# A change to a kernel

A Trainium2 kernel in Tile for eight cores. Each change is traced through the code before it is run; then its result is given, and at the end why.

## The inputs

From the reference program:

~~~python
D_MODEL = 1024
BATCH = 1
SEQ = 1024
DEPTH = 1
N_META = 16
GRID_W = 64
NA_WIN_ROWS = 8
NA_WIN_COLS = 16
NA_HEADS = 8
NA_HEAD_DIM = 64
NA_WIDTH = NA_HEADS * NA_HEAD_DIM
GLA_HEADS = 4
GLA_DK = 64
GLA_DV = 128
GLA_KW = GLA_HEADS * GLA_DK
GLA_VW = GLA_HEADS * GLA_DV
GLA_GATE_RANK = 16
GLA_GATE_TAU = 16.0
GLA_CHUNK = 64
MIX_WIDTH = NA_WIDTH + GLA_VW
IN_COLS = 3 * NA_WIDTH + 2 * GLA_KW + 2 * GLA_VW + 2 * GLA_GATE_RANK
D_FF = 2816
CONV_W = 3
RMS_EPS = 1e-6
kernel_name = 'hybrid_na_gla_convffn_encoder'
_drawn_inputs = setup_float32
def setup_float32(seed: int = 0) -> dict:
    key = jax.random.key(0)
    ks = jax.random.split(key, 20)
    f32 = jnp.float32
    def nrm(k, shape, scale):
        return jax.random.normal(k, shape, f32) * scale
    def gain(k, shape):
        return 1.0 + 0.1 * jax.random.normal(k, shape, f32)
    return {
        'x': nrm(ks[0], (BATCH, SEQ, D_MODEL), 1.0),
        'meta_tokens': nrm(ks[1], (N_META, D_MODEL), 1.0),
        'norm_mix_pre': gain(ks[2], (DEPTH, D_MODEL)),
        'w_in': nrm(ks[3], (DEPTH, D_MODEL, IN_COLS), D_MODEL ** -0.5),
        'na_rel_bias': nrm(ks[4], (DEPTH, NA_HEADS, 2 * NA_WIN_ROWS - 1, 2 * NA_WIN_COLS - 1), 0.5),
        'na_out_gain': gain(ks[5], (DEPTH, NA_WIDTH)),
        'gla_gate_up_fwd': nrm(ks[6], (DEPTH, GLA_GATE_RANK, GLA_KW), GLA_GATE_RANK ** -0.5),
        'gla_gate_bias_fwd': nrm(ks[7], (DEPTH, GLA_KW), 0.5),
        'gla_gate_up_bwd': nrm(ks[8], (DEPTH, GLA_GATE_RANK, GLA_KW), GLA_GATE_RANK ** -0.5),
        'gla_gate_bias_bwd': nrm(ks[9], (DEPTH, GLA_KW), 0.5),
        'gla_out_gain': gain(ks[10], (DEPTH, GLA_DV)),
        'w_o': nrm(ks[11], (DEPTH, MIX_WIDTH, D_MODEL), MIX_WIDTH ** -0.5),
        'norm_mix_post': gain(ks[12], (DEPTH, D_MODEL)),
        'norm_ffn_pre': gain(ks[13], (DEPTH, D_MODEL)),
        'w_ffn_in': nrm(ks[14], (DEPTH, D_MODEL, 2 * D_FF), D_MODEL ** -0.5),
        'ffn_conv_w': nrm(ks[15], (DEPTH, CONV_W, 2 * D_FF), CONV_W ** -0.5),
        'ffn_conv_b': nrm(ks[16], (DEPTH, 2 * D_FF), 0.02),
        'w_ffn_out': nrm(ks[17], (DEPTH, D_FF, D_MODEL), D_FF ** -0.5),
        'norm_ffn_post': gain(ks[18], (DEPTH, D_MODEL)),
    }
def setup_float32(seed=0):
    import zlib
    import numpy as np
    out = dict(_drawn_inputs(seed))
    spreads = {}
    factors = {'ffn_conv_b': 3.481}
    for name, (base, spread) in spreads.items():
        noise = np.random.default_rng([zlib.crc32(name.encode()), seed]).standard_normal(out[name].shape)
        drawn = base * np.exp(spread * noise) if base else spread * noise
        out[name] = __import__('jax').numpy.asarray(drawn.astype(out[name].dtype))
    for name, factor in factors.items():
        out[name] = (out[name] * factor).astype(out[name].dtype)
    return out
def setup_inputs():
    return {k: jnp.asarray(v).astype(jnp.bfloat16) for k, v in setup_float32(0).items()}
~~~

## The kernel

This version passes the check below. Parts that the changes do not touch are left out, as marked.

~~~python
import numpy as np
import ml_dtypes
from concourse import mybir
import concourse.bass as bass
from concourse.libnrt import ArmIdentity
from concourse.replica_groups import get_dma_mask_from_physical
BF = mybir.dt.bfloat16
F32 = mybir.dt.float32
U8 = mybir.dt.uint8
A = mybir.ActivationFunctionType
OP = mybir.AluOpType
AX = mybir.AxisListType
RANKS = ("core_a", "core_b", "hbm")
PAIRS = ("core_a", "core_b")
EPS = 1e-6
NEG = -1e30
LNEXP = "natural_log_exp_and_others"
ALL = [list(range(8))]
def input_shard_spec():
    return {
        "na_rel_bias": (None, RANKS, None, None),
        "gla_gate_up_fwd": (None, None, PAIRS),
        "gla_gate_bias_fwd": (None, PAIRS),
        "gla_gate_up_bwd": (None, None, PAIRS),
        "gla_gate_bias_bwd": (None, PAIRS),
    }
def _constants():
    c = np.zeros((128, 256), np.float32)
    c[:, 0:128] = np.eye(128)
    c[64:128, 128:192] = np.eye(64)
    c[64:128, 192:256] = np.eye(64)
    return c.astype(ml_dtypes.bfloat16)
def _halo_pick():
    h = np.zeros((16, 8, 2), np.float32)
    for r in range(8):
        h[r, r, 0] = 1.0
        h[8 + r, r, 1] = 1.0
    return h.reshape(16, 16).astype(ml_dtypes.bfloat16)
def _upper():
    m = np.zeros((128, 8, 64), np.uint8)
    for p in range(128):
        m[p, :, : p % 64] = 1
    return m.reshape(128, 512)
def kernel(tc, ins, outs):
    nc = tc.nc
    V, S, G, PE, SP = nc.vector, nc.scalar, nc.gpsimd, nc.tensor, nc.sync
    PS = bass.MemoryType.PSUM
    SYNC = mybir.DependencyInfo(mybir.DependencyClass.Sync, mybir.DependencyReason.DATA)
# ... lines 49 to 55 left out
    def apx(a, pattern):
        return bass.AP(a.tensor, a.offset, [list(a.ap[0])] + pattern)
    keep = tc.alloc_tile_pool(name="keep", bufs=1)
    psp = tc.alloc_tile_pool(name="psp", bufs=1, space=PS)
    xp = tc.alloc_tile_pool(name="xp", bufs=1, side="right")
    dram = tc.alloc_tile_pool(name="dr", bufs=1, space=bass.MemoryType.DRAM)
    att = tc.alloc_tile_pool(name="att", bufs=1)
    def big(shape=(128, 512), dt=F32, name="big"):
        return psp.tile(list(shape), dt, name=name, tag="big", bufs=3)
    def sps(name="S"):
        return psp.tile([128, 512], F32, name=name, tag="S", bufs=2)
    def trp(shape, dt=BF, name="trp"):
        return psp.tile(list(shape), dt, name=name, tag="tr", bufs=2)
    def sm(shape, dt=F32, name="sm"):
        return psp.tile(list(shape), dt, name=name, tag="sm", bufs=1)
    ET = mybir.EngineType
# ... lines 72 to 76 left out
    cst = keep.tile([128, 256], BF, name="cst")
    xt = [xp.tile([128, 1024], BF, name=f"xt{t}", tag="xt", bufs=6) for t in range(8)]
    mt = xp.tile([16, 1024], BF, name="mt")
    wA = xp.tile([128, 8, 512], BF, name="wA")
    stA = xp.tile([8, 128], BF, name="stA")
    stB = xp.tile([73, 128], BF, name="stB")
    stC = xp.tile([128, 128], BF, name="stC")
    S.dma_start(out=stA[:], in_=ins["norm_mix_pre"][0].rearrange("(a b) -> a b", b=128))
    S.dma_start(out=cst[:], in_=cst_d[:, :])
    S.dma_start(out=xt[0][:], in_=x[0:128, :])
    S.dma_start(out=mt[:], in_=meta[:, :])
    S.preload_act_table_set(LNEXP)
    ident = cst[:, 0:128]
    dup = cst[64:128, 128:256]
# ... lines 91 to 104 left out
    ones = keep.tile([128, 512], BF, name="ones")
    V.memset(ones[:], 1.0)
    eps = keep.tile([128, 1], F32, name="eps")
    V.memset(eps[:], EPS)
    one = keep.tile([128, 1], F32, name="one")
    V.memset(one[:], 1.0)
    rrow = att.tile([1, 512], BF, name="rrow", tag="rr", bufs=1)
    V.memset(rrow[:], 0.0)
    up = att.tile([33, 128], BF, name="up")
# ... lines 114 to 116 left out
    tp = att.tile([16, 482], BF, name="tp")
    ta = att.tile([16, 3, 23, 32], BF, name="ta")
    V.memset(ta[:], 0.0)
    cand = xp.tile([16, 1024], BF, name="cand")
    V.memset(cand[:], 0.0)
    uT = xp.tile([128, 8, 1040], BF, name="uT")
    fA = att.tile([128, 1088], BF, name="fA")
    fB = att.tile([128, 1088], BF, name="fB")
    fC = att.tile([128, 1088], BF, name="fC")
    fG = att.tile([128, 1088], BF, name="fG")
    qn = att.tile([64, 4, 16, 16], BF, name="qn")
    for f_ in (fA, fB, fC):
        V.memset(f_[:, 0:48], 0.0)
    zT = att.tile([33, 2 + 17 * 66], BF, name="zT")
# ... lines 131 to 135 left out
    sg = att.tile([128, 2], F32, name="sg")
# ... lines 137 to 140 left out
    Dm = att.tile([128, 64, 17], F32, name="Dm")
    V.memset(Dm[:, :, 0:1], 0.0)
    Tr = att.tile([128, 64, 17], F32, name="Tr")
    V.memset(Tr[:, :, 0:1], 0.0)
    Pt = [att.tile([128, 512], BF, name=f"P{i}") for i in range(3)]
    for i in range(3):
        V.memset(Pt[i][:, 400:512], 0.0)
    pay = att.tile([128, 8, 130], BF, name="pay")
    gpay = att.tile([128, 8, 130], BF, name="gpay")
    V.memset(pay[:, 7, 129:130], 0.0)
    V.memset(gpay[64:128, 7, 129:130], 0.0)
    At = att.tile([128, 9, 128], BF, name="At")
    V.memset(At[:], 0.0)
    rst = att.tile([128, 9, 66], BF, name="rst")
    V.memset(rst[:], 1.0)
    V.memset(rst[:, :, 0:1], 0.0)
    R = att.tile([128, 512], BF, name="R", tag="rr", bufs=1)
# ... lines 158 to 173 left out
    ball = att.tile([128, 2, 3, 12, 32], BF, name="ball")
    def sel(o, i, pat, base, cm):
        G.affine_select(o, i, pattern=pat, compare_op=OP.is_ge, fill=NEG, base=base, channel_multiplier=cm)
    def win(off):
        a_ = tp[:, off:off + 1]
        return bass.AP(a_.tensor, a_.offset, [list(a_.ap[0]), [31, 15], [1, 32]])
# ... lines 180 to 186 left out
    xo = xp.tile([128, 1024], BF, name="xo")
    pick = xp.tile([16, 2], BF, name="pick")
# ... lines 189 to 193 left out
    upm = att.tile([128, 512], U8, name="upm")
    G.dma_start(out=upm[:], in_=up_d[:, :])
    wo = keep.tile([128, 8, 1024], BF, name="wo")
    tav = ta[:]
    for rb in range(2):
        for ir in range(8):
            src = bass.AP(tav.tensor, tav.offset + 32 * (11 - 4 * rb - ir), [list(tav.ap[0]), [736, 3], [1, 384]])
            SP.dma_start(out=ball[16 * ir:16 * ir + 16, rb].rearrange("p t a b -> p t (a b)"), in_=src)
    for q in range(2):
        SP.dma_start(out=wo[0:64, 4 * q:4 * q + 4, :], in_=w_o[256 * q:256 * q + 256, :].rearrange("(s p) n -> p s n", p=64))
        SP.dma_start(out=wo[64:128, 4 * q:4 * q + 4, :], in_=w_o[512 + 256 * q:768 + 256 * q, :].rearrange("(s p) n -> p s n", p=64))
    gpost = keep.tile([128, 1024], BF, name="gpost")
    gp = ins["norm_ffn_post"][0]
    G.dma_start(out=gpost[:], in_=bass.AP(gp.tensor, gp.offset, [[0, 128], [1, 1024]]))
    NKEEP = 7
    wf = [keep.tile([128, 8, 2, 256], BF, name=f"wf{g}") if g < NKEEP else None for g in range(11)]
    def load_wf(g):
        for hf in range(2):
            SP.dma_start(out=wf[g][:, :, hf, :], in_=w_fi[:, :, 2816 * hf + 256 * g:2816 * hf + 256 * g + 256])
    load_wf(0)
    def row_masks(rb):
        lo, hi = (79, -80) if rb == 0 else (15, -16)
        b_ = ball[:, rb]
        sel(b_[:, :, 0:4, :], b_[:, :, 0:4, :], [[0, 3], [16, 4], [0, 32]], lo, -1)
        sel(b_[:, :, 8:12, :], b_[:, :, 8:12, :], [[0, 3], [-16, 4], [0, 32]], hi, 1)
    for g in range(1, 4):
        load_wf(g)
    def load_wf_half(g, hf):
        return SP.dma_start(out=wf[g][:, :, hf, :], in_=w_fi[:, :, 2816 * hf + 256 * g:2816 * hf + 256 * g + 256])
    vec = keep.tile([128, 73], F32, name="vec")
    vecC = keep.tile([128, 128], F32, name="vecC")
    gpre = keep.tile([128, 8], BF, name="gpre")
    gpre8 = keep.tile([128, 8], BF, name="gpre8")
    g_mix, g_fpre, g_wo = 0, 8, 16
    def col(i):
        return vec[:, i:i + 1]
    gbias = vec[:, 72:73]
    def tap(i, b):
        r = 44 * i + b
        return vecC[:, r:r + 1] if r < 128 else vec[:, 68 + r - 128:69 + r - 128]
    rs = {}
    def warm(n, nm="w"):
        ps = big(name="warm" + nm)
        for i in range(n):
            PE.matmul(ps[:], lhsT=ones[:, 0:128], rhs=ones[:], start=(i == 0), stop=(i == n - 1))
    ss = xp.tile([128, 9], F32, name="ss")
    V.memset(ss[:, 0:1], 0.0)
    def squares(tile_, p, c):
        junk = xp.tile([128, 1024], BF, name="junk", tag="junk", bufs=1)
        S.activation(junk[0:p, :], tile_[0:p, :], A.Square, accum_out=ss[0:p, c:c + 1])
    def rstds(a, b):
        S.activation(ss[:, a:b], ss[:, a:b], A.Ln, bias=eps[:, 0:1], scale=1.0 / 1024)
        S.activation(ss[:, a:b], ss[:, a:b], A.Exp, scale=-0.5)
    def scaled(tile_, p, c):
        xs = xp.tile([128, 1024], BF, name="xs", tag="xs", bufs=2)
        V.tensor_scalar(xs[0:p, :], tile_[0:p, :], ss[0:p, c:c + 1], None, OP.mult)
        return xs
    def flip(src, p):
        ps = trp([128, 8, 128], BF, "xtp")
        for kk in range(8):
            PE.transpose(ps[:, kk, 0:p], src[0:p, 128 * kk:128 * kk + 128], ident[0:p, 0:p])
        return ps
    def flipped(ps, p, c0):
        V.tensor_copy(uT[:, :, c0:c0 + p], ps[:, :, 0:p])
    def scale_w(c0, w, g_=None):
        V.tensor_tensor(wA[:, :, c0:c0 + w], wA[:, :, c0:c0 + w], apx((g_ or gpre)[:], [[1, 8], [0, w]]), OP.mult)
    def rstd_diag():
        d = []
        for t in range(4):
            dg = xp.tile([128, 128], BF, name="dg", tag="dg", bufs=4)
            V.tensor_scalar(dg[:], ident, ss[:, t + 1:t + 2], None, OP.mult)
            d.append(dg)
        return d
    def rstd_cols(d):
        ps = big(name="Rp")
        for t in range(4):
            PE.matmul(ps[:, 128 * t:128 * t + 128], lhsT=ones[:, 0:128], rhs=d[t][:], start=True, stop=True)
        S.activation(R[:], ps[:], A.Copy)
    def proj(h, b, mid=None):
        c0, d0 = 16 + 512 * h, 64 + 512 * h
        ps = big(name=f"pj{b}")
        for k in range(8):
            if k == 4 and mid:
                mid()
            PE.matmul(ps[:], lhsT=wA[:, k, 128 * b:128 * b + 128], rhs=uT[:, k, c0:c0 + 512], start=(k == 0), stop=(k == 7))
        return ps
    def proj_out(h, b, ps):
        d0 = 64 + 512 * h
        d = slice(d0, d0 + 512)
        if b == 0:
            zo = zv[0:32, 1 + 8 * h:9 + 8 * h, 1:65]
            if h == 0:
                V.tensor_tensor(fG[:, d], ps[:], R[:], OP.mult)
                G.tensor_copy(zo, fG[0:32, d].rearrange("p (n j) -> p n j", j=64))
            else:
                S.activation(zo, ps[0:32, :].rearrange("p (n j) -> p n j", j=64), A.Copy)
                S.activation(fG[64:128, d], ps[64:128, :], A.Copy)
            G.tensor_scalar(fG[64:128, d], fG[64:128, d], -80.0, None, OP.max)
        elif b == 1:
            if h == 0:
                V.tensor_tensor(fA[:, d], ps[:], R[:], OP.mult)
            else:
                S.activation(fA[:, d], ps[:], A.Copy)
            G.tensor_copy(qn[:, :, 8 * h:8 * h + 8, :].rearrange("p b r c -> p r b c"), fA[0:64, d].rearrange("p (r b c) -> p r b c", b=4, c=16))
        else:
            f_ = fB if b == 2 else fC
            if h == 0:
                V.tensor_tensor(f_[:, d], ps[:], R[:], OP.mult)
            elif b == 2:
                V.tensor_copy(f_[:, d], ps[:])
            else:
                S.activation(f_[:, d], ps[:], A.Copy)
    def proj_meta():
        ps = sm([128, 4, 16], name="pjm")
        for b in range(4):
            for k in range(8):
                PE.matmul(ps[:, b, :], lhsT=wA[:, k, 128 * b:128 * b + 128], rhs=uT[:, k, 0:16], start=(k == 0), stop=(k == 7))
        d = slice(48, 64)
        S.activation(zv[0:32, 0, 49:65], ps[0:32, 0, :], A.Copy)
        S.activation(fA[:, d], ps[:, 1, :], A.Copy)
        S.activation(fB[:, d], ps[:, 2, :], A.Copy)
        S.activation(fC[:, d], ps[:, 3, :], A.Copy)
        S.activation(fG[64:128, d], ps[64:128, 0, :], A.Copy)
        G.tensor_scalar(fG[64:128, d], fG[64:128, d], -80.0, None, OP.max)
    eT = att.tile([128, 17], F32, name="eT")
    q1 = att.tile([128, 17, 64], BF, name="q1")
    k1 = att.tile([128, 17, 64], BF, name="k1")
    k1f = k1[:].rearrange("p n j -> p (n j)")
    vt = att.tile([128, 9, 64], BF, name="vt")
    kt = att.tile([128, 9, 128], BF, name="kt")
    def pr(n):
        return (8, 64) if n == 0 else ((n - 1) // 2, 64 * ((n - 1) % 2))
    gt = {}
    HN = ((0, 9), (9, 17))
    def gp_(name, dt=F32):
        return att.tile([128, 9 * 66], dt, name=name, tag="gp" if dt == F32 else "gpb" + name, bufs=3 if dt == F32 else 1)
    def gates_mm(h):
        n0, n1 = HN[h]
        mn, sp = gp_("mn"), gp_("sp")
        gt[h] = [mn, sp, 66 * (n1 - n0)]
        pre = []
        for a, b in ((n0, n0 + 5 - h), (n0 + 5 - h, n1)):
            a0, a1 = 66 * a, 66 * b
            o = slice(a0 - 66 * n0, a1 - 66 * n0)
            ps = sps("pre")
            PE.matmul(ps[0:64, 0:a1 - a0], lhsT=up[:, 0:64], rhs=zT[:, 1 + a0:1 + a1], start=True, stop=True)
            PE.matmul(ps[64:128, 0:a1 - a0], lhsT=up[:, 64:128], rhs=zT[:, a0:a1], start=True, stop=True)
            pre.append((ps[:, 0:a1 - a0], o))
        gt[h].append(pre)
    def gates_abs(h):
        mn, sp, w, pre = gt[h]
        (pa, oa), (pb, ob) = pre
        S.activation(sp[:, oa], pa, A.Abs, bias=gbias)
        V.tensor_scalar(mn[:, ob], pb, gbias, 0.0, OP.add, OP.min)
        S.activation(sp[:, ob], pb, A.Abs, bias=gbias)
        V.tensor_scalar(mn[:, oa], pa, gbias, 0.0, OP.add, OP.min)
        S.activation(sp[:, 0:w], sp[:, 0:w], A.Exp, scale=-1.0)
        S.activation(sp[:, 0:w], sp[:, 0:w], A.Ln, bias=one[:, 0:1])
    def gates_scan(h):
        mn, sp, w, pre = gt[h]
        (V if h == 0 else G).tensor_tensor(mn[:, 0:w], mn[:, 0:w], sp[:, 0:w], OP.subtract)
        X = gp_("X")
        V.tensor_tensor_scan(X[:, 0:w], rst[:].rearrange("p n j -> p (n j)")[:, 0:w], mn[:, 0:w], 0.0, OP.mult, OP.add)
        gt[h] = X[:, 0:w].rearrange("p (n j) -> p n j", j=66)
    def gates_exp_k(h):
        n0, n1 = HN[h]
        S.activation(k1[:, n0:n1, :], gt[h][:, :, 1:65], A.Exp, scale=sg[:, 1:2])
    def gates_exp_q(h):
        n0, n1 = HN[h]
        S.activation(eT[:, n0:n1], gt[h][:, :, 65], A.Exp, scale=1.0 / 16)
        S.activation(q1[:, n0:n1, :], gt[h][:, :, 1:65], A.Exp, scale=sg[:, 0:1])
    def dup_qk(h):
        work = []
        p0 = sm([128, 2, 64], name="dup0") if h == 0 else None
        a, b = ((1, 9), (9, 17))[h]
        for i, (dst, src) in enumerate(((k1, fB), (q1, fA))):
            if h == 0:
                PE.matmul(p0[:, i, :], lhsT=dup, rhs=src[64:128, 0:64], start=True, stop=True)
                work.append((dst[:, 0, :], p0[:, i, :]))
            ps = trp([128, 512], F32, "dupp") if h == 0 else big(name="dupp")
            PE.matmul(ps[:], lhsT=dup, rhs=src[64:128, 64 * a:64 * b], start=True, stop=True)
            work.append((dst[:, a:b, :], ps[:].rearrange("p (n j) -> p n j", j=64)))
        yield
        for i, (d_, p_) in enumerate(work):
            if 2 * i == len(work):
                yield
            V.tensor_tensor(d_, p_, d_, OP.mult)
    def bigb(shape, name):
        return psp.tile(list(shape), BF, name=name, tag="big", bufs=3)
    def token_major_v(h):
        ps = bigb([128, 5, 64], "vtp")
        for s in range(4):
            c = 64 + 128 * (4 * h + s)
            PE.transpose(ps[:, s, :], fC[64:128, c:c + 128], ident[64:128, 64:128])
        if h == 0:
            PE.transpose(ps[64:128, 4, :], fC[64:128, 0:64], ident[64:128, 64:128])
        yield
        if h == 0:
            V.tensor_copy(vt[64:128, 8, :], ps[64:128, 4, :])
        V.tensor_copy(vt[:, 4 * h:4 * h + 4, :], ps[:, 0:4, :])
    def token_major_k(h):
        ps = bigb([128, 5, 128], "ktp")
        for s in range(4):
            c = 64 + 128 * (4 * h + s)
            PE.transpose(ps[:, s, :], k1f[:, c:c + 128], ident)
        if h == 0:
            PE.transpose(ps[0:64, 4, :], k1f[:, 0:64], ident)
        yield
        if h == 0:
            V.tensor_copy(kt[64:128, 8, :], ps[0:64, 4, :])
        V.tensor_copy(kt[:, 4 * h:4 * h + 4, :], ps[:, 0:4, :])
    def scores(h):
        pf, pb = big((128, 4, 64), name="Af"), big((128, 4, 64), name="Ab")
        for n in range(1 + 8 * h, 9 + 8 * h):
            s, p0 = pr(n)
            PE.matmul(pf[p0:p0 + 64, s - 4 * h, :], lhsT=k1[0:64, n, :], rhs=q1[0:64, n, :], start=True, stop=True)
            PE.matmul(pb[p0:p0 + 64, s - 4 * h, :], lhsT=k1[64:128, n, :], rhs=q1[64:128, n, :], start=True, stop=True)
        if h == 0:
            p2 = big((128, 2, 64), name="Af0")
            PE.matmul(p2[64:128, 0, :], lhsT=k1[0:64, 0, :], rhs=q1[0:64, 0, :], start=True, stop=True)
            PE.matmul(p2[0:64, 1, :], lhsT=k1[64:128, 0, :], rhs=q1[64:128, 0, :], start=True, stop=True)
        yield
        for p0 in (0, 64):
            o = At[p0:p0 + 64, 4 * h:4 * h + 4, p0:p0 + 64]
            S.activation(o, pf[p0:p0 + 64], A.Copy)
            V.copy_predicated(o, upm[p0:p0 + 64, 0:256].rearrange("p (n j) -> p n j", j=64), pb[p0:p0 + 64])
        if h == 0:
            S.activation(At[64:128, 8, 64:128], p2[64:128, 0, :], A.Copy)
            V.copy_predicated(At[64:128, 8, 64:128], upm[64:128, 0:64], p2[0:64, 1, :])
    sil = {}
    def silu_exp(h):
        a, b = ((48, 576), (576, 1088))[h]
        t2 = att.tile([128, 528], F32, name="t2", tag="t2", bufs=1)
        us = t2[64:128, 0:b - a]
        sil[h] = t2
        S.activation(us, fG[64:128, a:b], A.Exp, scale=-1.0)
        yield
        S.activation(us, us, A.Ln, bias=one[64:128, 0:1])
        yield
        S.activation(us, us, A.Exp, scale=-1.0)
        silu_mul(h)
    def silu_mul(h):
        a, b = ((48, 576), (576, 1088))[h]
        t2 = sil[h]
        us = t2[64:128, 0:b - a]
        o = 16 if h == 0 else 0
        G.tensor_tensor(gpay[64:128, 4 * h:4 * h + 4, 1:129], fG[64:128, 64 + 512 * h:576 + 512 * h].rearrange("p (d c) -> p d c", c=128),
                        t2[64:128, o:o + 512].rearrange("p (d c) -> p d c", c=128), OP.mult)
        if h == 0:
            G.tensor_tensor(gpay[64:128, 0, 0:1], fG[64:128, 63:64], t2[64:128, 15:16], OP.mult)
    def halos(p_, lo):
        G.tensor_copy(p_[lo:128, 1:8, 0:1], p_[lo:128, 0:7, 128:129])
        G.tensor_copy(p_[lo:128, 0:7, 129:130], p_[lo:128, 1:8, 1:2])
    SS = att.tile([128, 64, 17], BF, name="SS")
    Sr = att.tile([128, 17, 64], BF, name="Sr")
    def chunk_states():
        pd = []
        for par in range(2):
            ps = big((128, 8, 64), name="Dp")
            for i in range(8):
                m = 2 * i + 2 - par
                s, p0 = pr(m - 1)
                PE.matmul(ps[0:64, i, :], lhsT=kt[p0:p0 + 64, s, 0:64], rhs=vt[p0:p0 + 64, s, :], start=True, stop=True)
                s, p0 = pr(17 - m)
                PE.matmul(ps[64:128, i, :], lhsT=kt[p0:p0 + 64, s, 64:128], rhs=vt[p0:p0 + 64, s, :], start=True, stop=True)
            pd.append(ps)
        yield
        for par in range(2):
            o = Dm[:, :, 2 - par:17 - par:2]
            i_ = pd[par][:].rearrange("p m d -> p d m")
            if par:
                V.tensor_copy(o, i_)
            else:
                S.activation(o, i_, A.Copy)
    def chunk_decay():
        G.tensor_copy(Tr[0:64, :, 1:17], apx(eT[0:64, 0:16], [[0, 64], [1, 16]]))
        G.tensor_copy(Tr[64:128, :, 1:17], apx(eT[64:128, 15:16], [[0, 64], [-1, 16]]))
    def chunk_scan(hf):
        yield
        c = slice(32 * hf, 32 * hf + 32)
        V.tensor_tensor_scan(SS[:, c].rearrange("p d m -> p (d m)"), Dm[:, c].rearrange("p d m -> p (d m)"), Tr[:, c].rearrange("p d m -> p (d m)"), 0.0, OP.add, OP.mult)
        yield
        yield
        S.activation(Sr[0:64, :, c].rearrange("p m d -> p d m"), SS[0:64, c], A.Copy)
        V.tensor_copy(Sr[64:128, :, c].rearrange("p m d -> p d m"), apx(SS[64:128, 32 * hf:32 * hf + 1, 16:17], [[17, 32], [-1, 17]]))
    def gla_out(hb):
            ps = big((64, 4, 128), name="op")
            for i in range(4):
                s = 4 * hb + i
                PE.matmul(ps[:, i, :], lhsT=vt[:, s, :], rhs=At[:, s, :], start=True, stop=False)
                PE.matmul(ps[:, i, 0:64], lhsT=Sr[:, 2 * s + 1, :], rhs=q1[:, 2 * s + 1, :], start=False, stop=False)
                PE.matmul(ps[:, i, 64:128], lhsT=Sr[:, 2 * s + 2, :], rhs=q1[:, 2 * s + 2, :], start=False, stop=True)
            yield
            S.activation(pay[64:128, 4 * hb:4 * hb + 4, 1:129], ps[:], A.Copy)
    def gla_meta():
        ps = big((64, 64), name="op0")
        PE.matmul(ps[:], lhsT=Sr[:, 0, :], rhs=q1[:, 0, :], start=True, stop=False)
        PE.matmul(ps[:], lhsT=vt[64:128, 8, :], rhs=At[64:128, 8, 64:128], start=False, stop=True)
        yield
        V.tensor_copy(pay[64:128, 0, 0:1], ps[:, 63:64])
    Bk = fB[0:64, 64:1088].rearrange("p (r c) -> p r c", c=64)
    Cv = fC[0:64, 64:1088].rearrange("p (r c) -> p r c", c=64)
    KC = (0, 8, 24, 32)
    vn = att.tile([128, 16, 64], BF, name="vn")
    vm = att.tile([16, 64], BF, name="vm")
    tiles = [(rb, cb) for rb in range(2) for cb in range(4)]
    Sps, Dg, Tps, TS = {}, {}, {}, {}
    marks = []
    def na_values():
        ps = trp([128, 16, 64], BF, "vnp")
        for ci in range(4):
            vw = att.tile([64, 512], BF, name="vw", tag="vw", bufs=4)
            (G if ci % 2 else V).tensor_copy(vw[:].rearrange("p (r c) -> p r c", c=32), Cv[:, :, KC[ci]:KC[ci] + 32])
            for rg in range(4):
                PE.transpose(ps[:, 4 * ci + rg, :], vw[:, 128 * rg:128 * rg + 128], ident[0:64, 0:64])
        yield
        S.activation(vn[:], ps[:], A.Copy)
    def na_meta_values():
        ps = trp([16, 64], BF, "vmp")
        PE.transpose(ps[:], fC[0:64, 48:64], ident[0:64, 0:64])
        S.activation(vm[:], ps[:], A.Copy)
    def na_scores(t):
        rb, cb = tiles[t]
        kr0, kc0 = 4 * rb, KC[cb]
        ps = sps()
        ql = qn[:, cb, 8 * rb:8 * rb + 8, :].rearrange("p r c -> p (r c)")
        PE.matmul(ps[:, 0:384], lhsT=ql, rhs=Bk[:, kr0:kr0 + 12, kc0:kc0 + 32], start=True, stop=False)
        PE.matmul(ps[:, 0:384], lhsT=ident, rhs=ball[:, rb, (0, 1, 1, 2)[cb]].rearrange("p a b -> p (a b)"), start=False, stop=True)
        PE.matmul(ps[:, 384:400], lhsT=ql, rhs=fB[0:64, 48:64], start=True, stop=True)
        Sps[t] = ps
    def na_max(t):
        mx = att.tile([128, 1], F32, name="mx", tag="mx", bufs=3)
        V.tensor_reduce(mx[:], Sps[t][:, 0:400], axis=AX.X, op=OP.max, negate=True)
        Tps[t] = mx
    def na_exp(t):
        sm_ = att.tile([128, 1], F32, name="sum", tag="sum", bufs=3)
        S.activation(Pt[t % 3][:, 0:400], Sps[t][:, 0:400], A.Exp, bias=Tps[t][:, 0:1], accum_out=sm_[:])
        Dg[t] = sm_
    def na_diag(t):
        sm_ = Dg[t]
        marks.append(V.reciprocal(sm_[:], sm_[:]))
        dg = att.tile([128, 128], BF, name="pdg", tag="pdg", bufs=3)
        V.tensor_scalar(dg[:], ident, sm_[:, 0:1], None, OP.mult)
        Dg[t] = dg
    def na_flip(t):
        pt = trp([128, 4, 128], F32, "pt")
        for j in range(4):
            PE.matmul(pt[:, j, :], lhsT=Pt[t % 3][:, 128 * j:128 * j + 128], rhs=Dg[t][:], start=True, stop=True)
        TS[t] = att.tile([128, 4, 128], BF, name="PT", tag="PT", bufs=2)
        return pt
    def na_flip_copy(t, pt):
        S.activation(TS[t][:], pt[:], A.Copy)
    def na_out(t):
        rb, cb = tiles[t]
        po = sm([64, 128], name="po") if t < 6 else psp.tile([64, 128], F32, name="po", tag="S", bufs=2)
        for j in range(3):
            PE.matmul(po[:], lhsT=vn[:, 4 * cb + rb + j, :], rhs=TS[t][:, j, :], start=(j == 0), stop=False)
        PE.matmul(po[:], lhsT=vm[:], rhs=TS[t][0:16, 3, :], start=False, stop=True)
        return po
    def na_put(t, po):
        rb, cb = tiles[t]
        V.tensor_copy(pay[0:64, 4 * rb:4 * rb + 4, 1:129].rearrange("p d (e c) -> p d e c", e=2)[:, :, :, 16 * cb:16 * cb + 16],
                      po[:].rearrange("p (d e c) -> p d e c", d=4, e=2))
    def na_meta():
        ps = big([1, 16], name="Sm")
        PE.matmul(ps[:], lhsT=fA[0:64, 63:64], rhs=fB[0:64, 48:64], start=True, stop=True)
        yield
        mx = att.tile([1, 1], F32, name="mxm")
        V.tensor_reduce(mx[:], ps[:], axis=AX.X, op=OP.max, negate=True)
        sm_ = att.tile([1, 1], F32, name="summ")
        pm = att.tile([1, 16], BF, name="pm")
        S.activation(pm[:], ps[:], A.Exp, bias=mx[:, 0:1], accum_out=sm_[:])
        yield
        V.reciprocal(sm_[:], sm_[:])
        V.tensor_scalar(pm[:], pm[:], sm_[:, 0:1], None, OP.mult)
        yield
        pt = bigb([16, 2], "ptm")
        PE.transpose(pt[:, 0:1], pm[:], ident[0:1, 0:1])
        yield
        PTm = att.tile([16, 1], BF, name="PTm")
        V.tensor_copy(PTm[:], pt[:, 0:1])
        yield
        po = big([64, 1], name="pom")
        PE.matmul(po[:], lhsT=vm[:], rhs=PTm[:], start=True, stop=True)
        yield
        V.tensor_copy(pay[0:64, 0, 0:1], po[:])
    hT = keep.tile([128, 8, 130], BF, name="hT")
    def own_rows():
        yield
        ps = psp.tile([128, 8, 128], BF, name="xop", tag="S", bufs=2)
        for k in range(8):
            PE.transpose(ps[:, k, :], xo[:, 128 * k:128 * k + 128], ident)
        yield
        S.activation(hT[:, :, 1:129], ps[:], A.Copy)
        ps = psp.tile([128, 128], BF, name="vpc", tag="S", bufs=2)
        PE.transpose(ps[:], stC[:], ident)
        S.activation(vecC[:], ps[:], A.Copy)
    def own_halo():
        ps = sm([128, 8, 2], name="halo")
        for k in range(8):
            PE.matmul(ps[:, k, :], lhsT=cand[:, 128 * k:128 * k + 128], rhs=pick[:], start=True, stop=True)
        S.activation(hT[:, :, 0:130:129], ps[:], A.Copy)
    def run(p):
        for _ in p:
            pass
    warm(10)
    ps = sm([128, 8], BF, "vpa")
    PE.transpose(ps[:], stA[:], ident[0:8, 0:8])
    V.tensor_copy(gpre[:], ps[:])
    V.tensor_scalar(gpre8[:], gpre[:], 0.125, None, OP.mult)
    for t in range(4):
        squares(xt[t], 128, t + 1)
        if t == 0:
            squares(mt, 16, 0)
        ps = flip(xt[t], 128)
# ... lines 609 to 618 left out
    ps = flip(xs, 16)
# ... lines 620 to 623 left out
    rstds(5, 7)
    proj_out(0, 0, pj)
    pj = proj(0, 1)
    scale_w(384, 128)
# ... lines 628 to 632 left out
    xs5 = scaled(xt[5], 128, 6)
    ps = flip(xs, 128)
    ps5 = flip(xs5, 128)
    proj_out(0, 1, pj)
    proj_meta()
    proj_out(0, 2, pj2)
    flipped(ps, 128, 528)
    xs6 = scaled(xt[6], 128, 7)
    ps6 = flip(xs6, 128)
    xs7 = scaled(xt[7], 128, 8)
    flipped(ps5, 128, 656)
    psv = psp.tile([128, 73], BF, name="vpb", tag="S", bufs=2)
    PE.transpose(psv[:], stB[:], ident[0:73, 0:73])
    flipped(ps6, 128, 784)
    hold = []
    pj3 = proj(0, 3, lambda: hold.append(flip(xs7, 128)))
    V.tensor_copy(vec[:], psv[:])
    flipped(hold[0], 128, 912)
    run(silu_exp(0))
    gates_mm(0)
    pj = proj(1, 0)
    proj_out(0, 3, pj3)
    gates_abs(0)
    gates_scan(0)
    row_masks(0)
    row_masks(1)
    proj_out(1, 0, pj)
    pj2 = proj(1, 2)
    gates_mm(1)
    proj_out(1, 2, pj2)
    gates_abs(1)
    pj3 = proj(1, 3)
    gates_exp_k(0)
    na_scores(0)
    na_scores(1)
    proj_out(1, 3, pj3)
    dp0 = dup_qk(0)
    next(dp0)
    na_max(0)
    na_exp(0)
    pj1 = proj(1, 1)
    gates_scan(1)
    na_max(1)
    na_exp(1)
    next(dp0)
    na_meta_values()
    def step(t, *pieces):
        if 1 <= t <= 8:
            pt = na_flip(t - 1)
        if t < 6:
            na_scores(t + 2)
        if t >= 2:
            po = na_out(t - 2)
        if t < 8:
            na_diag(t)
        if t < 6:
            na_max(t + 2)
        if 1 <= t < 7:
            na_exp(t + 1)
        if 1 <= t <= 8:
            na_flip_copy(t - 1, pt)
        if t >= 2:
            na_put(t - 2, po)
        for p in pieces:
            next(p, None)
    s1 = silu_exp(1)
    mq = na_meta()
    k0, k1_, v0, v1 = token_major_k(0), token_major_k(1), token_major_v(0), token_major_v(1)
    cst_ = chunk_states()
    sc0, sc1, a0, a1 = chunk_scan(0), chunk_scan(1), scores(0), scores(1)
    g0, g1, gm = gla_out(0), gla_out(1), gla_meta()
    ow = own_rows()
    next(sc0), next(sc1), next(ow)
    nv = na_values()
    def act(f, *a):
        f(*a)
        yield
    step(0, nv, act(gates_exp_k, 1), act(proj_out, 1, 1, pj1), nv, act(gates_exp_q, 0), dp0, mq)
    dp1 = dup_qk(1)
    step(1, dp1, dp1, k0, v0, act(gates_exp_q, 1), k0, v0, mq)
    chunk_decay()
    for i in (0, 1):
        G.tensor_scalar(wo[:, i, :], wo[:, i, :], col(g_wo + i), None, OP.mult)
    step(2, k1_, v1, dp1, k1_, v1, cst_, cst_, mq)
    step(3, sc0, s1, a0)
    step(4, sc0, sc0, a0, sc1, mq)
    step(5, sc1, sc1, s1, mq, a1)
    step(6, a1, mq, g0, s1)
    halos(gpay, 64)
    own_halo()
    step(7, mq, g0, g1, gm, ow)
    step(8, g1, gm, ow)
    step(9)
    V.tensor_copy(pay[:, 1:8, 0:1], pay[:, 0:7, 128:129])
    last = V.tensor_copy(pay[:, 0:7, 129:130], pay[:, 1:8, 1:2])
    warm(6)
    def behind(d, i):
        tc.add_manual_dep(d.ins, i.ins.name, SYNC, reason="weights paced by the attention")
    for g, hf, t in ((4, 0, 0), (4, 1, 1), (5, 0, 2), (5, 1, 4)):
        behind(load_wf_half(g, hf), marks[t])
    xp.release()
    wp = tc.alloc_tile_pool(name="wp", bufs=1, side="right", reuse_waits="tile")
    w2 = wp.tile([128, 22, 1024], BF, name="w2")
    for s in (2, 3, 4):
        S.activation(wo[:, s, :], wo[:, s, :], A.Copy, scale=col(g_wo + s))
    for s in (5, 6, 7):
        V.tensor_scalar(wo[:, s, :], wo[:, s, :], col(g_wo + s), None, OP.mult)
    grx = keep.tile([128, 8, 130], BF, name="grx")
    mix = keep.tile([128, 8, 130], BF, name="mix")
    with tc.collective(replica_groups=ALL, shared_outs=[grx[64:128], mix[:]], sems=2) as cc:
        r0, r1_ = cc.sems
        n = cc.remote_dma_broadcast_einops(grx[64:128], gpay[64:128], remote_sem=r0, rearrange="R p S f -> S p R f")
        n2 = cc.remote_dma_broadcast_einops(mix[:], pay[:], remote_sem=r1_, rearrange="R p S f -> S p R f")
        cc.wait_inc(r0, n, acquire=[grx[64:128]])
        cc.wait_inc(r1_, n2, acquire=[mix[:]])
    att.release()
    fp = tc.alloc_tile_pool(name="fp", bufs=1, reuse_waits="tile")
    wq = tc.alloc_tile_pool(name="wq", bufs=1, side="right", reuse_waits="tile")
    sq = fp.tile([128, 8, 130], BF, name="sq")
    arrived = V.tensor_tensor(sq[:, 0:4], mix[:, 0:4], mix[:, 0:4], OP.mult)
    V.tensor_tensor(sq[:, 4:8], mix[:, 4:8], mix[:, 4:8], OP.mult)
    for hf in range(2):
        behind(load_wf_half(6, hf), arrived)
    for j in range(11):
        SP.dma_start(out=w2[:, 2 * j:2 * j + 2, :], in_=w_fo[:, 2 * j:2 * j + 2, :])
    for g in range(NKEEP, 11):
        wf[g] = wq.tile([128, 8, 2, 256], BF, name=f"wf{g}")
        load_wf(g)
    V.tensor_tensor(mix[64:128], mix[64:128], grx[64:128], OP.mult)
    rn = fp.tile([128, 4, 130], BF, name="rn")
    lt = fp.tile([128, 130], F32, name="lt")
    lt2 = fp.tile([128, 390], F32, name="lt2")
    nsc = fp.tile([128, 1], F32, name="nsc")
    V.memset(nsc[0:64], 1.0 / 512)
    V.memset(nsc[64:128], 1.0 / 128)
    psn = sm([128, 130], name="psn")
    psg = big((128, 3, 130), name="psg")
    for h in range(4):
        for e in range(2):
            PE.matmul(psn[64:128, :] if h == 0 else psg[64:128, h - 1, :], lhsT=ones[64:128, 0:64], rhs=sq[64:128, 2 * h + e, :], start=(e == 0), stop=(e == 1))
        if h == 1:
            for s in range(8):
                PE.matmul(psn[0:64, :], lhsT=ones[0:64, 0:64], rhs=sq[0:64, s, :], start=(s == 0), stop=(s == 7))
    warm(9, "1")
    S.activation(lt[:, 0:130], psn[:], A.Ln, bias=eps[:, 0:1], scale=nsc[:, 0:1])
    S.activation(lt2[64:128], psg[64:128].rearrange("p a b -> p (a b)"), A.Ln, bias=eps[64:128, 0:1], scale=1.0 / 128)
    S.activation(rn[:, 0, :], lt[:, 0:130], A.Exp, scale=-0.5)
    S.activation(rn[64:128, 1:4, :], lt2[64:128].rearrange("p (a b) -> p a b", b=130), A.Exp, scale=-0.5)
    V.tensor_tensor(mix[:, 0:2], mix[:, 0:2], apx(rn[:, 0, :], [[0, 2], [1, 130]]), OP.mult)
    V.tensor_tensor(mix[0:64, 2:8], mix[0:64, 2:8], apx(rn[0:64, 0, :], [[0, 6], [1, 130]]), OP.mult)
    m_ = mix[64:128, 2:8, :].rearrange("p (h e) f -> p h e f", e=2)
    V.tensor_tensor(m_, m_, apx(rn[64:128, 1, :], [[130, 3], [0, 2], [1, 130]]), OP.mult)
    sq2 = fp.tile([128, 8, 130], BF, name="sq2")
    sq3 = fp.tile([128, 8, 130], BF, name="sq3")
    cr = fp.tile([128, 8, 130], BF, name="cr")
    mg = fp.tile([128, 8, 130], BF, name="mg")
    mgg = fp.tile([128, 8, 130], BF, name="mgg")
    sqh = fp.tile([128, 8, 130], BF, name="sqh")
    hg = fp.tile([128, 8, 130], BF, name="hg")
    G.tensor_tensor(sqh[:], hT[:], hT[:], OP.mult)
    G.tensor_tensor(hg[:], hT[:], apx(vec[:, g_fpre:g_fpre + 1], [[1, 8], [0, 130]]), OP.mult)
    pss, psa, psb = sm([128, 130], name="pss"), sps("psa"), sps("psb")
    def row_sums(t, which=(0, 1, 2)):
        for w in which:
            p_, q_ = ((pss, sq2), (psa[:, 0:130], sq3), (psb[:, 0:130], cr))[w]
            for k in range(3 * t, min(8, 3 * t + 3)):
                PE.matmul(p_[:], lhsT=ones[:, 0:128], rhs=q_[:, k, :], start=(k == 0), stop=(k == 7))
    hs = fp.tile([128, 130], F32, name="hs")
    lr = fp.tile([128, 130], F32, name="lr")
    r1 = fp.tile([128, 130], BF, name="r1")
    for t in range(3):
        nb = 3 if t < 2 else 2
        c = slice(3 * t, 3 * t + nb)
        ps = big((128, 3, 130), name=f"mo{t}")
        for i in range(nb):
            m = 3 * t + i
# ... lines 809 to 812 left out
        if t == 1:
            hsum = big((128, 130), name="hsum")
            for k in range(8):
                PE.matmul(hsum[:], lhsT=ones[:, 0:128], rhs=sqh[:, k, :], start=(k == 0), stop=(k == 7))
        if t == 2:
            S.activation(sq2[:, c, :], ps[:, 0:nb, :], A.Square)
            row_sums(2, (0,))
            S.activation(lr[:], pss[:], A.Ln, bias=eps[:, 0:1], scale=1.0 / 1024)
            S.activation(r1[:], lr[:], A.Exp, scale=-0.5)
        V.tensor_tensor(mg[:, c, :], ps[:, 0:nb, :], apx(vec[:, g_mix + 3 * t:g_mix + 3 * t + 1], [[1, nb], [0, 130]]), OP.mult)
        if t < 2:
            S.activation(sq2[:, c, :], ps[:, 0:nb, :], A.Square)
            S.activation(sq3[:, c, :], mg[:, c, :], A.Square)
        else:
            V.tensor_tensor(sq3[:, c, :], mg[:, c, :], mg[:, c, :], OP.mult)
        if t == 1:
# ... lines 829 to 833 left out
    r2 = fp.tile([128, 130], BF, name="r2")
    tt = fp.tile([128, 130], F32, name="tt")
    bc4 = [[0, 4], [1, 130]]
    u = fp.tile([128, 8, 130], BF, name="u")
    h2 = fp.tile([128, 8, 130], BF, name="h2")
# ... lines 839 to 846 left out
    V.tensor_tensor(mgg[:, cb_], mgg[:, cb_], hg[:, cb_], OP.add)
    S.activation(lr[:], tt[:], A.Ln, bias=eps[:, 0:1], scale=1.0 / 1024)
    S.activation(r2[:], lr[:], A.Exp, scale=-0.5)
    for c in (ca, cb_):
        V.tensor_tensor(u[:, c], mgg[:, c], apx(r2[:], bc4), OP.mult)
    G.tensor_tensor(h2[:], mg[:], apx(r1[:], [[0, 8], [1, 130]]), OP.mult)
    G.tensor_tensor(h2[:], h2[:], hT[:], OP.add)
    psp.release()
    order.__exit__(None, None, None)
    pf_ = tc.alloc_tile_pool(name="pf", bufs=1, space=PS, reuse_waits="tile")
    y = [pf_.tile([128, 512], F32, name=f"y{i}") for i in range(2)]
    gT = fp.tile([128, 22, 128], BF, name="gT")
    LAG = 5
    def ffn_out(j, halves=(0, 1)):
        for hf in halves:
            PE.matmul(y[hf][:], lhsT=gT[:, j, :], rhs=w2[:, j, 512 * hf:512 * hf + 512], start=(j == 0), stop=(j == 21))
    NOS = mybir.DependencyInfo(mybir.DependencyClass.NoSync, mybir.DependencyReason.SCHED_ONLY)
    h2t = fp.tile([128, 1024], BF, name="h2t")
    def residual():
        ps = pf_.tile([128, 8, 128], BF, name="h2p")
        for k in range(8):
            tr_ = PE.transpose(ps[:, k, :], h2[:, k, 1:129], ident)
            tc.add_manual_dep(tr_.ins, mm.ins.name, NOS, reason="residual inside the ffn")
        V.tensor_copy(h2t[:], ps[:].rearrange("p a b -> p (a b)"))
    for j in range(22):
# ... lines 872 to 875 left out
        for hf in range(2):
            b = 22 * hf + j
            ps = pf_.tile([128, 130], F32, name="ff", tag="ff", bufs=5)
            for k in range(8):
                mm = PE.matmul(ps[:], lhsT=wf[g][:, k, hf, 128 * i:128 * i + 128], rhs=u[:, k, :], start=(k == 0), stop=(k == 7))
            c = fp.tile([128, 128], F32, name="cv", tag="cv", bufs=8)
            S.activation(c[:], ps[:, 1:129], A.Identity, bias=vec[:, 24 + b:25 + b], scale=tap(1, b))
            V.scalar_tensor_tensor(c[:], ps[:, 0:128], tap(0, b), c[:], OP.mult, OP.add)
            V.scalar_tensor_tensor(c[:], ps[:, 2:130], tap(2, b), c[:], OP.mult, OP.add)
            cs.append(c)
        lastg = S.activation(cs[1][:], cs[1][:], A.Gelu_apprx_tanh)
        (V if j == 21 else G).tensor_tensor(gT[:, j, :], cs[0][:], cs[1][:], OP.mult)
        if j >= LAG:
            ffn_out(j - LAG)
# ... lines 890 to 894 left out
    tc.add_manual_dep(pre.ins, lastg.ins.name, NOS, reason="table after the last gelu")
    fs = fp.tile([128, 2], F32, name="fs")
    jk = fp.tile([128, 512], BF, name="jk", tag="jk", bufs=2)
    sq0 = S.activation(jk[:], y[0][:], A.Square, accum_out=fs[:, 0:1])
    tc.add_manual_dep(sq0.ins, pre.ins.name, NOS, reason="table before the last norm")
    mine = fp.tile([128, 1024], BF, name="mine")
    yg = fp.tile([128, 1024], BF, name="yg")
    V.tensor_scalar(fs[:, 0:1], fs[:, 0:1], 1.0 / 1024, EPS, OP.mult, OP.add)
    jk = fp.tile([128, 512], BF, name="jk2", tag="jk", bufs=2)
    S.activation(jk[:], y[1][:], A.Square, accum_out=fs[:, 1:2])
    V.tensor_tensor(yg[:, 0:512], y[0][:], gpost[:, 0:512], OP.mult)
    V.tensor_tensor(yg[:, 512:1024], y[1][:], gpost[:, 512:1024], OP.mult)
    S.activation(fs[:, 1:2], fs[:, 1:2], A.Ln, bias=fs[:, 0:1], scale=1.0 / 1024)
    rl = fp.tile([128, 1], F32, name="rl")
    S.activation(rl[:], fs[:, 1:2], A.Exp, scale=-0.5)
    S.activation(yg[:, 512:1024], yg[:, 512:1024], A.Copy, scale=rl[:, 0:1])
    V.scalar_tensor_tensor(mine[:, 0:512], yg[:, 0:512], rl[:, 0:1], h2t[:, 0:512], OP.mult, OP.add)
# ... lines 912 to 917 left out
    GROUPS = tuple((r,) for r in range(1, 8))
# ... lines 919 to 925 left out
                def mk(r):
                    return get_dma_mask_from_physical(chip[r].pa.phys, t.phys)
# ... lines 928 to 945 left out
~~~

## The check

Each version is built for the chip and then run in the instruction-level simulator with its race detector on. The run must end, and the outputs must be finite and agree with the reference within bounds. A version can fail by a data race, a semaphore race, a deadlock, NaN or inf, wrong values, a read of memory that it has not written, or a refusal by the build. The simulator fills memory that was never written with NaN and refuses most reads of bytes that still belong to an earlier tile. Tile gives a tile its slot at its first write; tiles of one tag take their slots in the order in which the code first writes them, while other ready work may be reordered; a deadlock over slots is found when the kernel is built. The race detector takes semaphore waits and drains, with what follows from them, as order. Queue order serves between TensorE's matmuls and transposes, except in the row-tile case below; on another engine it does not order a compute instruction's write after an earlier compute instruction's read, whatever the distance. It also counts as data races, when nothing orders them, two engines on one PSUM bank and 32-partition quadrant, reads included; two matmuls from different row tiles of one tiling mode into one bank and quadrant; and two Pool instructions in which different Q7 cores both read or both write the same 16 partitions, the cores being counted from each operand's start partition. A wait on an engine's compute instruction covers its earlier compute instructions. Most reads of SBUF or PSUM bytes last written under another tensor's name are refused, padding included.

## Change 1, to the kernel above

~~~diff
--- before.py
+++ after.py
@@ -358,39 +358,36 @@
     def gates_exp_k(h):
         n0, n1 = HN[h]
         S.activation(k1[:, n0:n1, :], gt[h][:, :, 1:65], A.Exp, scale=sg[:, 1:2])
+    def gates_exp_t(h):
+        n0, n1 = HN[h]
+        S.activation(eT[:, n0:n1], gt[h][:, :, 65], A.Exp, scale=1.0 / 16)
     def gates_exp_q(h):
         n0, n1 = HN[h]
-        S.activation(eT[:, n0:n1], gt[h][:, :, 65], A.Exp, scale=1.0 / 16)
         S.activation(q1[:, n0:n1, :], gt[h][:, :, 1:65], A.Exp, scale=sg[:, 0:1])
-    def dup_qk(h):
+    def dup_one(h, dst, src, early=False):
         work = []
-        p0 = sm([128, 2, 64], name="dup0") if h == 0 else None
         a, b = ((1, 9), (9, 17))[h]
-        for i, (dst, src) in enumerate(((k1, fB), (q1, fA))):
-            if h == 0:
-                PE.matmul(p0[:, i, :], lhsT=dup, rhs=src[64:128, 0:64], start=True, stop=True)
-                work.append((dst[:, 0, :], p0[:, i, :]))
-            ps = trp([128, 512], F32, "dupp") if h == 0 else big(name="dupp")
-            PE.matmul(ps[:], lhsT=dup, rhs=src[64:128, 64 * a:64 * b], start=True, stop=True)
-            work.append((dst[:, a:b, :], ps[:].rearrange("p (n j) -> p n j", j=64)))
-        yield
-        for i, (d_, p_) in enumerate(work):
-            if 2 * i == len(work):
-                yield
+        if h == 0:
+            p0 = sm([128, 64], name="dup0")
+            PE.matmul(p0[:], lhsT=dup, rhs=src[64:128, 0:64], start=True, stop=True)
+            work.append((dst[:, 0, :], p0[:]))
+        ps = trp([128, 512], F32, "dupp") if early else big(name="dupp")
+        PE.matmul(ps[:], lhsT=dup, rhs=src[64:128, 64 * a:64 * b], start=True, stop=True)
+        work.append((dst[:, a:b, :], ps[:].rearrange("p (n j) -> p n j", j=64)))
+        yield
+        for d_, p_ in work:
             V.tensor_tensor(d_, p_, d_, OP.mult)
     def bigb(shape, name):
         return psp.tile(list(shape), BF, name=name, tag="big", bufs=3)
-    def token_major_v(h):
-        ps = bigb([128, 5, 64], "vtp")
-        for s in range(4):
-            c = 64 + 128 * (4 * h + s)
+    def token_major_v():
+        ps = bigb([128, 9, 64], "vtp")
+        for s in range(8):
+            c = 64 + 128 * s
             PE.transpose(ps[:, s, :], fC[64:128, c:c + 128], ident[64:128, 64:128])
-        if h == 0:
-            PE.transpose(ps[64:128, 4, :], fC[64:128, 0:64], ident[64:128, 64:128])
-        yield
-        if h == 0:
-            V.tensor_copy(vt[64:128, 8, :], ps[64:128, 4, :])
-        V.tensor_copy(vt[:, 4 * h:4 * h + 4, :], ps[:, 0:4, :])
+        PE.transpose(ps[64:128, 8, :], fC[64:128, 0:64], ident[64:128, 64:128])
+        yield
+        V.tensor_copy(vt[:, 0:8, :], ps[:, 0:8, :])
+        V.tensor_copy(vt[64:128, 8, :], ps[64:128, 8, :])
     def token_major_k(h):
         ps = bigb([128, 5, 128], "ktp")
         for s in range(4):
@@ -666,15 +663,21 @@
     na_scores(0)
     na_scores(1)
     proj_out(1, 3, pj3)
-    dp0 = dup_qk(0)
-    next(dp0)
+    dk0, dk1, dq0, dq1 = dup_one(0, k1, fB, True), dup_one(1, k1, fB), dup_one(0, q1, fA), dup_one(1, q1, fA)
+    next(dk0)
     na_max(0)
     na_exp(0)
     pj1 = proj(1, 1)
+    nv, va = na_values(), token_major_v()
+    next(nv)
     gates_scan(1)
     na_max(1)
+    gates_exp_k(1)
+    gates_exp_t(0)
+    gates_exp_t(1)
+    next(dk0, None)
     na_exp(1)
-    next(dp0)
+    chunk_decay()
     na_meta_values()
     def step(t, *pieces):
         if 1 <= t <= 8:
@@ -697,31 +700,28 @@
             next(p, None)
     s1 = silu_exp(1)
     mq = na_meta()
-    k0, k1_, v0, v1 = token_major_k(0), token_major_k(1), token_major_v(0), token_major_v(1)
+    k0, k1_ = token_major_k(0), token_major_k(1)
     cst_ = chunk_states()
     sc0, sc1, a0, a1 = chunk_scan(0), chunk_scan(1), scores(0), scores(1)
     g0, g1, gm = gla_out(0), gla_out(1), gla_meta()
     ow = own_rows()
     next(sc0), next(sc1), next(ow)
-    nv = na_values()
     def act(f, *a):
         f(*a)
         yield
-    step(0, nv, act(gates_exp_k, 1), act(proj_out, 1, 1, pj1), nv, act(gates_exp_q, 0), dp0, mq)
-    dp1 = dup_qk(1)
-    step(1, dp1, dp1, k0, v0, act(gates_exp_q, 1), k0, v0, mq)
-    chunk_decay()
+    step(0, dk1, act(proj_out, 1, 1, pj1), va, nv, va, dk1, k0, k0)
     for i in (0, 1):
         G.tensor_scalar(wo[:, i, :], wo[:, i, :], col(g_wo + i), None, OP.mult)
-    step(2, k1_, v1, dp1, k1_, v1, cst_, cst_, mq)
-    step(3, sc0, s1, a0)
-    step(4, sc0, sc0, a0, sc1, mq)
-    step(5, sc1, sc1, s1, mq, a1)
-    step(6, a1, mq, g0, s1)
+    step(1, k1_, k1_, cst_, act(gates_exp_q, 0), dq0, cst_, dq0, mq)
+    step(2, sc0, act(gates_exp_q, 1), dq1, a0, dq1, mq)
+    step(3, sc0, sc0, sc1, a0, mq)
+    step(4, sc1, sc1, mq, a1, s1)
+    step(5, mq, a1, g0, s1, mq)
+    step(6, g0, mq, g1, gm, s1, ow)
     halos(gpay, 64)
     own_halo()
-    step(7, mq, g0, g1, gm, ow)
-    step(8, g1, gm, ow)
+    step(7, g1, gm, ow)
+    step(8)
     step(9)
     V.tensor_copy(pay[:, 1:8, 0:1], pay[:, 0:7, 128:129])
     last = V.tensor_copy(pay[:, 0:7, 129:130], pay[:, 1:8, 1:2])
~~~

### Trace

1. Hunks in the diff's order.
 - `gates_exp_t` is split out of `gates_exp_q`. It touches `eT` and the tiles in `gt`.
 - `dup_qk` becomes `dup_one`, one destination per generator. `dup0` shrinks to `[128, 64]` in tag "sm". `dupp` sits in "tr" only when `early`, otherwise in "big".
 - `token_major_v` is merged into one "big" tile `[128, 9, 64]` BF.
 - The prelude starts `dk0`, `nv`, `gates_exp_k(1)`, both `gates_exp_t` and `chunk_decay` before step 0.
 - The step schedule is rewritten for every generator. "big" has 3 slots, "S" 2, "tr" 2, "sm" 1.

2. Is each generator driven to its end? Count yields plus one.
 - `dk0`: prelude, twice. `dk1`: step 0, twice. `dq0`: step 1, twice. `dq1`: step 2, twice.
 - `nv`: prelude and step 0. `va`, `k0`: step 0, twice. `k1_`, `cst_`: step 1, twice.
 - `chunk_scan` has three yields, so four nexts. `sc0`: initial, step 2, step 3 twice. `sc1`: initial, step 3, step 4 twice.
 - `mq` has six yields, so seven nexts: steps 1, 2, 3, 4, 5, 5, 6. `s1` has two yields: steps 4, 5, 6. `ow`: initial, 6, 7.
 - `a0`: 2, 3. `a1`: 4, 5. `g0`: 5, 6. `g1`, `gm`: 6, 7.
 All of them finish, so no part of `pay`, `gpay` or `Sr` is dropped.

3. `eT` and `Tr`. `gates_exp_t(0)` writes `eT[:, 0:9]` and `gates_exp_t(1)` writes `eT[:, 9:17]`. Both stand in the code before `chunk_decay()`, whose reads are columns 0..15 forwards and 15..0 backwards. `Tr[:, :, 0:1]` keeps its memset. The first reader of `Tr` is the scan in `sc0` at step 2. Every column has a writer under its own name.

4. "gp" has three slots. First writes go `sp0`, `mn0`, `X0`, `sp1`, `mn1`, `X1`. `X0` now stays live until `gates_exp_q(0)` in step 1. Does `X1` starve? In `gates_scan(1)` the subtract is the last read of `sp1`, so its slot is free before the scan writes `X1`, and `X0` can stay. Nothing later carries that tag in the printed code. Keeping both X tiles to step 2 costs nothing.

5. `k1` order. `gates_exp_k(0)` precedes `dk0`'s `V.tensor_tensor(d_, p_, d_, OP.mult)` on `k1[:, 0]` and `k1[:, 1:9]`. `gates_exp_k(1)` precedes `dk1`'s multiply on 9:17 in step 0. `k0` transposes `k1f` chunks 0..8 and `k1_` chunks 9..16, each after its multiply. `q1`: `exp_q(0)` then `dq0` in step 1, `exp_q(1)` then `dq1` in step 2. `dq0` and `dq1` read `fA`, complete since `proj_out(1, 1, pj1)` in step 0. `scores(0)` in step 2 needs `q1` 0..8, `scores(1)` in step 4 needs 9..16. All are in place.

6. Merged `token_major_v`. Size is 9*64*2 = 1152 bytes, inside one bank. Inputs all come from `fC[64:128]`, one row tile, so no two row tiles meet in the bank. Slot 8 is written only on partitions 64..127, and the read is `ps[64:128, 8, :]`. `vt[0:64, 8]` stays unwritten, but its users go through `pr(0) = (8, 64)` or name `vt[64:128, 8, :]`. `fC[64:128, 0:64]` has its memset up to 48 and `proj_meta` above. No unwritten byte is read.

7. Tags "sm" and "tr". "tr": `dupp` (early), `vnp`, `vmp`, then `pt`. `vmp` is written after `next(dk0, None)`, whose multiply frees `dupp`; `vnp` is freed in step 0 and `pt` first appears in step 1. "sm": `dup0` of `dk0` is freed before step 0; that of `dq0` opens and closes in step 1; `po` starts in step 2 and closes in the same step. `halo` falls between steps 6 and 7, after `na_put(4)`.

8. Tag "S". Score 7 is written in step 5 and read by `na_exp(7)` in step 6 before `ow` writes `xop`. By then score 6 is free as well. `xop` is copied and `vpc` handled in step 7; `na_out(6)` and `na_out(7)` take "S" in steps 8 and 9. At most two are live.

9. Tag "big", by hand.
 - Step 0: `pj1`, `dupp`, `vtp`; `pj1` is freed by `proj_out`, then `vtp` and `dupp`, then `ktp`.
 - Step 1: `ktp`, freed; two `Dp`; `dupp` of `dq0` makes three; all are freed; `Sm` opens.
 - Step 2: `Sm` and `dupp` of `dq1` are live when `a0` asks for `Af`, `Ab` and `Af0`. That is five tiles for three slots. Is this a deadlock?

10. Following it: `Af` takes the third slot and `Ab` waits. `dupp` is released by the Vector multiply in `dq1`, which needs its matmul, issued before `a0`, and `exp_q(1)` on ScalarE. `Sm` is released by `V.tensor_reduce(mx...)` and the `S.activation(pm...)` in `mq`'s second part. None of these needs a matmul of `a0`, nor sits behind a Vector or Scalar instruction that does, because `a0`'s first half is TensorE only. The step's earlier work, `na_flip(1)`, `na_scores(4)` and `na_out(0)`, precedes `a0` on TensorE. So `Ab` and then `Af0` obtain slots although the code frees them later. No cycle exists; TensorE only stalls.

11. "big" afterwards. Step 3 frees `a0`'s three tiles. Step 4: `ptm`, `Af`, `Ab`, exactly three. Step 5: `mq` frees `ptm`, `a1` frees two, then `op` and `pom`. Step 6: `g0` and `mq` free both, then `op` and `op0`, freed in step 7. This fits.

12. GLA data. `g0` in step 5 reads `Sr` over all 64 columns: half 0 is copied in step 3, half 1 in step 4. `At` slots 0..3 come from `a0` in step 3, slots 4..7 from `a1` in step 5, before `g1` in step 6. `halos(gpay, 64)` follows `s1`'s third next, which calls `silu_mul(1)`. `pay[0:64, 0, 0:1]` is written by `mq` in step 6.

13. Pool neighbours of the moved `chunk_decay`. Its second copy starts at partition 64, so its cores differ from those of the 128-partition subtract in `gates_scan(1)`. The two are ordered through the scan, `gates_exp_t(1)` on ScalarE and the read of `eT`. The `vw` copies start at partition 0 and match. The `wo` scaling shares no bytes with `Tr` or `eT`, but it also covers 128 partitions from 0, so its cores differ from the second copy's as well.

14. Operand rules. The multiplies take one PSUM input each, which the Trainium skill's PSUM page permits for VectorE; `chunk_decay` on Pool touches SBUF only. There is no new SBUF tile, so no space sum is needed.

15. Weighing. No fault was found. The riskiest place is the five "big" tiles in step 2; it closes on `V.tensor_tensor(d_, p_, d_, OP.mult)` and the `S.activation(pm[:], ps[:], A.Exp, ...)`, neither of which waits on `a0`. A slot deadlock is the remaining doubt, with Pool core overlap behind it. The forecast is that the version passes.

Verdict before the run: it passes the check (chance of passing: 87 in 100).

### Result

The version passed the check.

## Why change 1 passed

A near version deadlocked:

~~~text
concourse.bass_interp.DeadlockException: Deadlock detected!
Tile po_810 (needed by I-811, InstMatmult from kernel.py::547) is waiting for a slot of tag 'sm' of pool 'psp' (bufs=1); all of that tag's slots are held by dup0_792.
If the tiles on a line above must be live at the same time, raise bufs= for their tag or give some of them another tag.
Core 0, ins I-812, InstMatmult from kernel.py::547 deadlocked waiting for instruction I-811, InstMatmult from kernel.py::547 to start in instruction I-812
Core 0, ins I-813, InstMatmult from kernel.py::547 deadlocked waiting for instruction I-812, InstMatmult from kernel.py::547 to start in instruction I-813
[cut]
~~~

From that version to this one:

~~~diff
--- before.py
+++ after.py
@@ -713,6 +713,6 @@
     for i in (0, 1):
         G.tensor_scalar(wo[:, i, :], wo[:, i, :], col(g_wo + i), None, OP.mult)
-    step(1, k1_, k1_, cst_, act(gates_exp_q, 0), dq0, cst_, mq)
-    step(2, sc0, dq0, act(gates_exp_q, 1), dq1, a0, dq1, mq)
+    step(1, k1_, k1_, cst_, act(gates_exp_q, 0), dq0, cst_, dq0, mq)
+    step(2, sc0, act(gates_exp_q, 1), dq1, a0, dq1, mq)
     step(3, sc0, sc0, sc1, a0, mq)
     step(4, sc1, sc1, mq, a1, s1)
~~~

The tightest place is tag "sm", which has one slot (`bufs=1` in `sm`). It serves both `dup0` in `dup_one` and `po` in `na_out` for t < 6. The slot returns only once `V.tensor_tensor(d_, p_, d_, OP.mult)` has read `dup0`.

In the passing version `step(1, ..., dq0, cst_, dq0, mq)` starts and finishes `dq0`, so `dup0` is read before `step(2, ...)` calls `na_out(0)`.

In the near version the second `dq0` stands among step 2's pieces. Pieces run after `po = na_out(t - 2)` and `na_put(t - 2, po)`. The message names the pair: `po_810`, needed by I-811, waits for the "sm" slot held by `dup0_792`. The printed part of the message does not name what holds up the multiply. Likely it sits on VectorE behind `na_put(0)`, which reads `po`, so the wait closes on itself. The rule, from the message and the code, is that, where an engine issues in the written order, a one-slot tag must see its old tile's last reader before a wait on that reader's engine that depends on the new tile.

`dq1` writes no `dup0`, because h is 1. In step 2 it shares "big" with `Sm` and the tiles of `scores(0)`. Their late frees are not behind VectorE or ScalarE work that needs `scores(0)`, so TensorE can merely wait.

On a chip. No chip run of this version is shown, and a pass in the simulator leaves that open.

The trace in hindsight. Step 7 decided it: its words on `dup0`, "that of `dq0` opens and closes in step 1; `po` starts in step 2", state exactly what the near version breaks. Step 15 instead named "big" in step 2 as the riskiest place. That argument holds, yet "sm" is where a small move deadlocks.

Step 4 is false in "Keeping both X tiles to step 2": the last read of `X0` is `gates_exp_q(0)` in step 1, as the same step says, and only `X1` lasts to step 2. The conclusion is unaffected.

The pass settles, for the simulator, the slot doubt and the Pool overlap doubt left in step 15.

To carry over. When generator pieces are moved between pipeline steps in an order pinned by `manual_schedule`, check for each one-slot PSUM tag that the old tile's last reader is issued before any same-engine instruction that reads the next tile.
